# A change to a kernel

A Trainium2 kernel in Tile. Each change is traced through the code before it is run; then its result is given, and at the end why.

## The inputs

From the reference program:

~~~python
D_MODEL = 1024
BATCH = 1
SEQ = 256
DEPTH = 2
HEAD_DIM = 64
BLOCK = 128
WINDOW = 128
A_Q_HEADS = 8
A_KV_HEADS = 2
A_GROUP = A_Q_HEADS // A_KV_HEADS
B_HEADS = 4
B_V_DIM = 2 * HEAD_DIM
D_FF = 2816
RMS_EPS = 1e-6
NEG_INF = -1e30
A_Q_COLS = A_Q_HEADS * HEAD_DIM
A_KV_COLS = A_KV_HEADS * HEAD_DIM
B_QK_COLS = B_HEADS * 2 * HEAD_DIM
B_V_COLS = B_HEADS * B_V_DIM
IN_COLS = A_Q_COLS + 2 * A_KV_COLS + 2 * B_QK_COLS + B_V_COLS
MIX_WIDTH = A_Q_COLS + B_V_COLS
SPLITS = list(np.cumsum([A_Q_COLS, A_KV_COLS, A_KV_COLS, B_QK_COLS, B_QK_COLS]))
kernel_name = "hybrid_swa_sink_diffattn_alibi_macaron"
_drawn_inputs = setup_inputs
def setup_inputs(seed: int = 0) -> dict:
    key = jax.random.key(seed)
    ks = jax.random.split(key, 24)
    f32 = jnp.float32
    def nrm(k, shape, scale):
        return jax.random.normal(k, shape, f32) * scale
    def gain(k, shape):
        return 1.0 + 0.02 * jax.random.normal(k, shape, f32)
    return {
        "x": jax.random.normal(ks[0], (BATCH, SEQ, D_MODEL), f32),
        "ffn1_norm": gain(ks[1], (DEPTH, D_MODEL)),
        "ffn1_w_gate": nrm(ks[2], (DEPTH, D_MODEL, D_FF), D_MODEL ** -0.5),
        "ffn1_w_up": nrm(ks[3], (DEPTH, D_MODEL, D_FF), D_MODEL ** -0.5),
        "ffn1_w_down": nrm(ks[4], (DEPTH, D_FF, D_MODEL), D_FF ** -0.5),
        "mix_norm": gain(ks[5], (DEPTH, D_MODEL)),
        "w_in": nrm(ks[6], (DEPTH, D_MODEL, IN_COLS), D_MODEL ** -0.5),
        "sink": nrm(ks[7], (DEPTH, A_Q_HEADS), 0.5),
        "lam_q1": nrm(ks[8], (DEPTH, HEAD_DIM), 0.1),
        "lam_k1": nrm(ks[9], (DEPTH, HEAD_DIM), 0.1),
        "lam_q2": nrm(ks[10], (DEPTH, HEAD_DIM), 0.1),
        "lam_k2": nrm(ks[11], (DEPTH, HEAD_DIM), 0.1),
        "diff_subln": gain(ks[12], (DEPTH, B_V_DIM)),
        "w_out": nrm(ks[13], (DEPTH, MIX_WIDTH, D_MODEL), MIX_WIDTH ** -0.5),
        "ffn2_norm": gain(ks[14], (DEPTH, D_MODEL)),
        "ffn2_w_gate": nrm(ks[15], (DEPTH, D_MODEL, D_FF), D_MODEL ** -0.5),
        "ffn2_w_up": nrm(ks[16], (DEPTH, D_MODEL, D_FF), D_MODEL ** -0.5),
        "ffn2_w_down": nrm(ks[17], (DEPTH, D_FF, D_MODEL), D_FF ** -0.5),
        "final_norm": gain(ks[18], (D_MODEL,)),
    }
def setup_inputs(seed=0):
    import zlib
    import numpy as np
    out = dict(_drawn_inputs(seed))
    spreads = {}
    factors = {'ffn1_norm': 4.012,
     'sink': 47.0,
     'lam_q1': 2.725,
     'diff_subln': 18.475,
     'ffn2_norm': 5.64,
     'final_norm': 8.422,
     'lam_k2': 4.095}
    for name, (base, spread) in spreads.items():
        noise = np.random.default_rng([zlib.crc32(name.encode()), seed]).standard_normal(out[name].shape)
        drawn = base * np.exp(spread * noise) if base else spread * noise
        out[name] = __import__('jax').numpy.asarray(drawn.astype(out[name].dtype))
    for name, factor in factors.items():
        out[name] = (out[name] * factor).astype(out[name].dtype)
    return out
~~~

## The kernel

This version passes the check below. Lines that stand in the diff are not repeated here, as marked.

~~~python
import math
from contextlib import ExitStack
import concourse.bass as bass
import concourse.tile as tile
from concourse import mybir
from concourse.masks import make_identity
from concourse._compat import with_exitstack
F32 = mybir.dt.float32
F32R = mybir.dt.float32r
AF = mybir.ActivationFunctionType
ALU = mybir.AluOpType
P = 128
D = 1024
S = 256
DEPTH = 2
# ... lines 16 to 21 stand in the diff
BIG = 1e33
LOOK = 2
N_RAW, N_HI, N_LO = 3, 3, 3
N_S4 = 18
@with_exitstack
def trunk(ctx: ExitStack, tc: tile.TileContext, x, n1, g1, u1, d1, nm, w_in, sink,
          lq1, lk1, lq2, lk2, subln, w_out, n2, g2, u2, d2, nf, out):
    nc = tc.nc
    pe, act, dve, pool, sp = nc.tensor, nc.scalar, nc.vector, nc.gpsimd, nc.sync
    const = ctx.enter_context(tc.tile_pool(name="const", bufs=1))
    wp = ctx.enter_context(tc.tile_pool(name="wp", bufs=1))
    s4 = ctx.enter_context(tc.tile_pool(name="s4", bufs=N_S4))
    tp = ctx.enter_context(tc.tile_pool(name="tp", bufs=1))
    ps = ctx.enter_context(tc.tile_pool(name="ps", bufs=1, space=bass.MemoryType.PSUM))
    uid = [0]
    def nm_(s):
        uid[0] += 1
        return f"{s}_{uid[0]}"
    def bank():
        return ps.tile([P, 512], F32, tag="ps", bufs=8, name=nm_("ps"))
    def halves(b):
        return b.rearrange("p (a n) -> p a n", a=2)
    def blk(dt=F32R):
        return s4.tile([P, 2, 512], dt, tag="s4", name=nm_("s4"))
    def tmp(tag="tmp", bufs=5, shape=(P, 2, 256), dt=F32):
        return tp.tile(list(shape), dt, tag=tag, bufs=bufs, name=nm_(tag))
    f = lambda t: t.bitcast(F32)
    specs = []
    loaded = {}
    paired = set()
    pooled = set()
    fine = {2, 3}
    def rows(w, c0, n, k0=0, kn=None):
        kn = (w.shape[0] // P if kn is None else kn)
        return w[k0 * P:(k0 + kn) * P, c0:c0 + n].rearrange("(k p) n -> p k n", p=P)
    def plain(w, c0, n, k0=0, kn=None):
        src = rows(w, c0, n, k0, kn)
        kn = src.shape[1]
        return (kn, n, lambda t: [(t, src)])
    def emit_load(i):
        kn, n, moves = specs[i]
        raw = wp.tile([P, kn, n], F32, tag="raw", bufs=N_RAW, name=nm_("raw"))
        hi = wp.tile([P, kn, n], F32R, tag="whi", bufs=N_HI, name=nm_("whi"))
        lo = wp.tile([P, kn, n], F32R, tag="wlo", bufs=N_LO, name=nm_("wlo"))
        loaded[i] = (hi, lo)
        cuts = [0, kn // 2, kn] if i > 1 and (i not in fine or kn < 4) else [kn * j // 4 for j in range(5)]
        for dst, src in moves(raw):
            if i > 1:
                sp.dma_start(dst, src)
            else:
                for a, b in zip(cuts, cuts[1:]):
                    sp.dma_start(dst[:, a:b], src[:, a:b])
                    yield
        for a, b in zip(cuts, cuts[1:]):
            if n == D:
                views = [(t[0][:, a:b, c:c + 512], t[1][:, a:b, c:c + 512], t[2][:, a:b, c:c + 512])
                         for t in [(raw, hi, lo)] for c in (0, 512)]
            elif i not in paired:
                views = [(raw[:, a:b], hi[:, a:b], lo[:, a:b])]
            else:
                views = [(raw.rearrange("p k (s c d) -> p c k s d", s=2, c=2)[:, c, a:b],
                          hi.rearrange("p k (c s d) -> p c k s d", s=2, c=2)[:, c, a:b],
                          lo.rearrange("p k (c s d) -> p c k s d", s=2, c=2)[:, c, a:b]) for c in range(2)]
            for r_, h_, l_ in views:
                act.copy(h_, r_)
                eng = pool if i in pooled and a in cuts[2:] else dve
                eng.tensor_tensor(l_, r_, f(h_), op=ALU.subtract)
            if i < 2:
                yield
    nxt = [0, 0]
    def weights():
        i = nxt[0]
        nxt[0] += 1
        while i > 1 and nxt[1] <= min(i + LOOK, len(specs) - 1):
            for _ in emit_load(nxt[1]):
                pass
# ... lines 98 to 116 stand in the diff
            specs.append(plain(wi, c0, 256))
        specs.append(plain(wi, KA, 256))
        for c in range(2):
            def qa_moves(t, c=c, wi=wi):
                return [(t[:, :, h * P:(h + 1) * P], rows(wi, QA + h * 256 + c * P, P)) for h in range(2)]
            paired.add(len(specs))
            specs.append((KC, 256, qa_moves))
        for k0 in (0, 4):
            specs.append(plain(wi, VB, 512, k0, 4))
        pooled.update(range(mixed + 4, len(specs)))
        wo = w_out[l]
        for k0 in (4, 6):
            specs.append(plain(wo, 0, D, k0, 2))
        for k0 in (0, 2):
            def o_moves(t, k0=k0, wo=wo):
                return [(t[g * 64:g * 64 + 64], wo[g * 256 + k0 * 64:g * 256 + (k0 + 2) * 64].rearrange("(k p) n -> p k n", p=64))
# ... lines 133 to 191 stand in the diff
    pool.memset(ones, 1.0)
    mhalf = const.tile([P, 8], F32, name="mhalf")
    pool.memset(mhalf, -0.5)
    gcol = const.tile([P, NG], F32, name="gcol")
    gsl = bank()
    pe.transpose(gsl[:, 0:16], grow1, ident[:16, :16])
# ... lines 198 to 214 stand in the diff
    distA = const.tile([P, 2, S], F32, name="distA")
    qscA = const.tile([P, 4], F32, name="qscA")
    qscB = const.tile([P, 4], F32, name="qscB")
    snk = const.tile([P, DEPTH, 4, 2, 2], F32, name="snk")
    snk_in = const.tile([P, DEPTH * 8], F32, name="snk_in")
    nsnk = const.tile([P, DEPTH, 4, 2, 2], F32, name="nsnk")
    lin = const.tile([P, 4, DEPTH * 64], F32, name="lin")
    lsum = const.tile([P, 2, DEPTH], F32, name="lsum")
    lpr = const.tile([P, 2, DEPTH * 64], F32, name="lpr")
    nlam = const.tile([P, DEPTH], F32, name="nlam")
    gsub = const.tile([P, DEPTH], F32, name="gsub")
    slopeA = [2.0 ** -(h + 1) for h in range(8)]
    slopeB = [2.0 ** -(2 * (h + 1)) for h in range(4)]
    lam_init = [0.8 - 0.6 * math.exp(-0.3 * l) for l in range(DEPTH)]
    def attention_constants():
        for i, g in enumerate((nm, n2)):
            pool.dma_start(grow[i * 16:(i + 1) * 16], g.rearrange("l (k p) -> (l k) p", p=P))
        pool.dma_start(grow[32:34], subln)
        gsl = bank()
        pe.transpose(gsl[:, 0:NG - 16], grow, ident[:NG - 16, :NG - 16])
        dve.tensor_copy(gcol[:, 16:NG], gsl[:, 0:NG - 16])
        pool.iota(dist_i, pattern=[[P, 2], [-1, S]], base=0, channel_multiplier=1)
        dflat = distB.rearrange("p a b -> p (a b)")
        aflat = distA.rearrange("p a b -> p (a b)")
        dve.tensor_copy(aflat, dist_i)
        dve.scalar_tensor_tensor(dflat, in0=aflat, scalar=-1.0, in1=aflat, op0=ALU.mult, op1=ALU.max)
        dve.tensor_scalar(aflat, dflat, 128.5, BIG, op0=ALU.is_gt, op1=ALU.mult)
        dve.tensor_tensor(aflat, aflat, dflat, op=ALU.add)
        for c in range(4):
            pool.memset(qscA[0:64, c:c + 1], -0.125 / slopeA[c])
            pool.memset(qscA[64:128, c:c + 1], -0.125 / slopeA[c + 4])
            pool.memset(qscB[:, c:c + 1], -0.125 / slopeB[c])
        pool.dma_start(snk_in, sink.rearrange("l h -> (l h)").partition_broadcast(P))
        sv = snk_in.rearrange("p (l s c) -> p l c s", l=DEPTH, s=2)
        for t in range(2):
            for l in range(DEPTH):
                pool.tensor_copy(snk[:, l, :, t, :], sv[:, l])
        pool.tensor_scalar(nsnk.rearrange("p a b c d -> p (a b c d)"), snk.rearrange("p a b c d -> p (a b c d)"),
                           -1.0, 0.0, op0=ALU.mult, op1=ALU.add)
        for i, a in enumerate((lq1, lk1, lq2, lk2)):
            pool.dma_start(lin[:, i], a.rearrange("l d -> (l d)").partition_broadcast(P))
    def make_lam():
        for i in range(2):
            pool.tensor_tensor(lpr[:, i], lin[:, 2 * i], lin[:, 2 * i + 1], op=ALU.mult)
        dve.tensor_reduce(lsum.rearrange("p a b -> p (a b)"),
                          lpr.rearrange("p a (l d) -> p (a l) d", l=DEPTH), axis=mybir.AxisListType.X, op=ALU.add)
        lex = const.tile([P, 2, DEPTH], F32, name="lex")
        act.activation(lex, lsum, AF.Exp)
        dve.tensor_tensor(nlam, lex[:, 1], lex[:, 0], op=ALU.subtract)
# ... lines 264 to 284 stand in the diff
    def bc(r, n=2):
        return r.unsqueeze(1).to_broadcast([P, n, S])
    KALL = [(k, k) for k in range(KC)]
    def narrow(acc, w, j, xs, kcs, first, last):
        hi, lo = w
        for i, (wk, xk) in enumerate(kcs):
            wh = hi[:, wk, j * P:(j + 1) * P]
            wl = lo[:, wk, j * P:(j + 1) * P]
            xv = xs[xk // 2][:, xk % 2]
# ... lines 294 to 367 stand in the diff
        den_a = tmp("den_a", 1, (P, 4, 4))
        def k_finish(t, n, names):
            kt = blk()
            split(kt[:, :n], t[:, :n])
            for i in range(n):
                kbs[names[i]] = kt[:, i]
        def rmul(sl):
            t = tmp()
            dve.tensor_tensor(t, sl, bc(norm.R), op=ALU.mult)
            return t
        def q_finish(sl, sc):
            t = tmp()
            q = tp.tile([P, 2, 512], F32R, tag="q", bufs=3, name=nm_("q"))
            for i in range(2):
                dve.scalar_tensor_tensor(t[:, i], in0=sl[:, i], scalar=sc[i], in1=norm.R, op0=ALU.mult, op1=ALU.mult)
            split(q, t)
            return [q[:, 0], q[:, 1]]
        def scores(q, kb, dist, slopes, init, den):
            sl = [bank(), bank()]
            for t in range(2):
                qh, ql = slice(t * P, (t + 1) * P), slice(S + t * P, S + (t + 1) * P)
                kh, kl = slice(0, S), slice(S, 512)
                for i, (qc, kc) in enumerate(((qh, kh), (ql, kh), (qh, kl))):
                    for a in range(2):
                        pp = slice(a * 64, a * 64 + 64)
                        pe.matmul(sl[a][:, t * S:(t + 1) * S], lhsT=q[pp, qc], rhs=kb[pp, kc],
                                  start=i == 0 and t == 0, stop=i == 2 and t == 1)
            e = blk(F32)
            negm = tmp("negm", 4, (P, 4))
            for t in range(2):
                for a in range(2):
                    n = 2 * t + a
                    c = slice(a * 256, a * 256 + 256)
                    dve.tensor_tensor_reduce(out=e[:, t, c], in0=sl[a][:, t * S:(t + 1) * S], in1=dist[:, t], scale=slopes[a],
                                             scalar=init[n], op0=ALU.add, op1=ALU.min, accum_out=negm[:, n:n + 1])
                    act.activation(e[:, t, c], e[:, t, c], AF.Exp, scale=-1.0, bias=negm[:, n:n + 1],
                                   accum_out=den[:, n:n + 1])
            return e, negm
        def soft_b(h, q):
            den = den_b[:, h]
            e, _ = scores(q, kbs["b", h], distB, [slopeB[h]] * 2, [3e38] * 4, den)
            d2 = den.rearrange("p (t a) -> p a t", a=2)
            r = tmp("rc", 4, (P, 2))
            dve.reciprocal(r, d2[:, 1])
            dve.scalar_tensor_tensor(r, in0=r, scalar=nlam[:, l:l + 1], in1=d2[:, 0], op0=ALU.mult, op1=ALU.mult)
            for t in range(2):
                dve.scalar_tensor_tensor(e[:, t, 0:256], in0=e[:, t, 256:512], scalar=r[:, t:t + 1],
                                         in1=e[:, t, 0:256], op0=ALU.mult, op1=ALU.add)
            return e
        def soft_a(c, q):
            ns = nsnk[:, l, c].rearrange("p t s -> p (t s)")
            den = den_a[:, c]
            e, negm = scores(q, kbs["a"], distA, [slopeA[c], slopeA[c + 4]], [ns[:, n:n + 1] for n in range(4)], den)
            es = tmp("es", 4, (P, 4))
            dve.tensor_tensor(es, negm, snk[:, l, c].rearrange("p t s -> p (t s)"), op=ALU.add)
# ... lines 423 to 429 stand in the diff
        q1 = q_finish(ngroup(norm, weights()), [qscB[:, 2:3], qscB[:, 3:4]])
        a_b = [soft_b(0, q0[0]), soft_b(1, q0[1])]
        tkv = rmul(ngroup(norm, weights()))
        k_finish(tkv, 1, ["a"])
        a_b += [soft_b(2, q1[0]), soft_b(3, q1[1])]
        qA0 = q_finish(ngroup(norm, weights()), [qscA[:, 0:1], qscA[:, 1:2]])
        vsl = halves(bank())
        vA = tmp("vA", 1, (P, 2, P))
        for kc in range(2):
            pe.transpose(vsl[:, kc, 0:P], tkv[:, 1, kc * P:(kc + 1) * P], ident)
        act.copy(vA, vsl[:, :, 0:P])
        qA1 = q_finish(ngroup(norm, weights()), [qscA[:, 2:3], qscA[:, 3:4]])
        p_a = [soft_a(0, qA0[0]), soft_a(1, qA0[1])]
        def keys_first(pick):
            out_ = blk(F32)
            for kc in range(2):
                tsl = bank()
                for i in range(4):
                    pe.transpose(tsl[:, i * P:(i + 1) * P], pick(kc, i), ident)
                (act.copy if kc == 0 else dve.tensor_copy)(out_[:, kc], tsl)
            return out_
        def keys_first_b(hp):
            return keys_first(lambda kc, i: a_b[2 * hp + i // 2][:, i % 2, kc * P:(kc + 1) * P])
        def keys_first_a(c):
            return keys_first(lambda kc, i: p_a[c][:, i % 2, (i // 2) * 256 + kc * P:(i // 2) * 256 + (kc + 1) * P])
        aT = [keys_first_b(0)]
        vB = tp.tile([P, 2, 512], F32, tag="v", bufs=1, name=nm_("v"))
        vsl = [bank() for _ in range(2)]
        for k0 in (0, 4):
            hi, lo = weights()
            for k in range(4):
                kk = k0 + k
                xv = norm.xs[kk // 2][:, kk % 2]
                for t in range(2):
                    xh, xl = xv[:, t * P:(t + 1) * P], xv[:, S + t * P:S + (t + 1) * P]
                    pe.matmul(vsl[t], lhsT=xh, rhs=hi[:, k], start=kk == 0, stop=False)
                    pe.matmul(vsl[t], lhsT=xl, rhs=hi[:, k], start=False, stop=False)
                    pe.matmul(vsl[t], lhsT=xh, rhs=lo[:, k], start=False, stop=kk == KC - 1)
            if k0 == 0:
                p_a += [soft_a(2, qA1[0]), soft_a(3, qA1[1])]
                aT.append(keys_first_b(1))
                pT = [keys_first_a(0)]
        for t in range(2):
            act.activation(vB[:, t], vsl[t], AF.Copy, scale=norm.r[:, t:t + 1])
        for c in range(1, 4):
            pT.append(keys_first_a(c))
        oT = [blk() for _ in range(4)]
        osl = [bank() for _ in range(2)]
        for t in range(2):
            for h in range(HB):
                for kc in range(2):
                    c0 = (h % 2) * 256 + t * P
                    pe.matmul(osl[t][:, h * P:(h + 1) * P], lhsT=aT[h // 2][:, kc, c0:c0 + P],
                              rhs=vB[:, kc, h * P:(h + 1) * P], start=kc == 0, stop=kc == 1)
        oa = [bank() for _ in range(2)]
        for t in range(2):
            for c in range(4):
                for a in range(2):
                    for kc in range(2):
                        c0 = a * 256 + t * P
                        pe.matmul(oa[t][:, c * P + a * 64:c * P + a * 64 + 64], lhsT=pT[c][:, kc, c0:c0 + P],
                                  rhs=vA[:, kc, a * 64:a * 64 + 64], start=kc == 0, stop=kc == 1)
        ss = tmp("ss", 1, (P, 2, HB))
        for h in range(HB):
            for t in range(2):
                j_ = tmp("junk", 2, (P, P))
                act.activation(j_, osl[t][:, h * P:(h + 1) * P], AF.Square, accum_out=ss[:, t, h:h + 1])
        d1 = den_b.rearrange("p h (t a) -> p a t h", a=2)[:, 0]
        dd = tmp("dd", 1, (P, 2, HB))
        dve.scalar_tensor_tensor(dd, in0=d1, scalar=EPS, in1=d1, op0=ALU.mult, op1=ALU.mult)
        dve.scalar_tensor_tensor(ss, in0=ss, scalar=1.0 / P, in1=dd, op0=ALU.mult, op1=ALU.add)
        rb = tmp("rb", 1, (P, 2, HB))
        pool.tensor_tensor(rb.rearrange("p t h -> p (t h)"), ss.rearrange("p t h -> p (t h)"), mhalf, op=ALU.pow)
        on = blk(F32)
        for t in range(2):
            dve.tensor_tensor(on[:, t].rearrange("p (h d) -> p h d", h=HB), osl[t].rearrange("p (h d) -> p h d", h=HB),
                              rb[:, t].unsqueeze(2).to_broadcast([P, HB, P]), op=ALU.mult)
        ra = tmp("ra", 1, (P, 4, 4))
        dve.reciprocal(ra, den_a)
        oan = blk(F32)
        for t in range(2):
            dve.tensor_tensor(oan[:, t].rearrange("p (c a d) -> p c a d", c=4, a=2),
                              oa[t].rearrange("p (c a d) -> p c a d", c=4, a=2),
                              ra[:, :, 2 * t:2 * t + 2].unsqueeze(3).to_broadcast([P, 4, 2, 64]), op=ALU.mult)
        def turned(o):
            tsl = [bank(), bank()]
            for c in range(4):
                for t in range(2):
                    pe.transpose(tsl[c // 2][:, (c % 2) * 256 + t * P:(c % 2) * 256 + (t + 1) * P],
                                 o[:, t, c * P:(c + 1) * P], ident)
            return [halves(b) for b in tsl]
        for hp, src in enumerate(turned(on)):
            dst = oT[2 + hp]
# ... lines 523 to 620 stand in the diff
_OUTS = [((1, S, D), "float32")]
def kernel(**inputs):
    import numpy as _np
    import concourse.bacc as _bacc
    import concourse.tile as _tile
    from concourse import mybir as _mybir
    from concourse.bass_utils import run_bass_kernel_spmd as _run
    nc = _bacc.Bacc("TRN2", target_bir_lowering=False, num_devices=1)
    arrays, args = {}, []
    for name in _INS:
        a = _np.ascontiguousarray(inputs[name])
        arrays[f"in_{name}_dram"] = a
        args.append(nc.dram_tensor(f"in_{name}_dram", a.shape, _mybir.dt.from_np(a.dtype), kind="ExternalInput").ap())
    for i, (shape, dtype) in enumerate(_OUTS):
        dt = _mybir.dt.from_np(_np.dtype(dtype))
        args.append(nc.dram_tensor(f"out_{i}_dram", shape, dt, kind="ExternalOutput").ap())
    with _tile.TileContext(nc, schedule_with_timeline_sim=True) as tc:
        trunk(tc, *args)
    r = _run(nc, [arrays], core_ids=[0])
    got = tuple(r.results[0][f"out_{i}_dram"] for i in range(len(_OUTS)))
    return got[0]
~~~

## The check

Each version is built for the chip and then run in the instruction-level simulator with its race detector on. The run must end, and the outputs must be finite and agree with the reference within bounds. A version can fail by a data race, a semaphore race, a deadlock, NaN or inf, wrong values, a read of memory that it has not written, or a refusal by the build. The simulator fills memory that was never written with NaN and refuses most reads of bytes that still belong to an earlier tile. Tile gives a tile its slot at its first write; tiles of one tag take their slots in the order in which the code first writes them, while other ready work may be reordered; a deadlock over slots is found when the kernel is built.

## Change 1, to the kernel above

~~~diff
--- before.py
+++ after.py
@@ -16,6 +16,7 @@
 FF = 2816
 KC = D // P
 FC = FF // P
+NGRP = FF // 512
 HB = 4
 EPS = 1e-6
 QA, KA, VA, QB, KB, VB = 0, 512, 640, 768, 1280, 1792
@@ -98,19 +99,21 @@
             nxt[1] += 1
         return loaded.pop(i)
     for l in range(DEPTH):
-        def ffn_specs(wg, wu, wd, last):
-            for b in range(FC // 2):
-                specs.append(plain(wg[l], b * 256, 256))
-                specs.append(plain(wu[l], b * 256, 256))
-            if not last:
-                for j in range(4):
-                    for k0 in (0, 8, 16):
-                        specs.append(plain(wd[l], j * 256, 256, k0, min(8, FC - k0)))
-            else:
-                for j in range(2):
-                    for k0 in range(0, FC, 4):
-                        specs.append(plain(wd[l], j * 512, 512, k0, min(4, FC - k0)))
-        ffn_specs(g1, u1, d1, False)
+        def ffn_specs(wg, wu, wd):
+            down = lambda g, h: plain(wd[l], h * 512, 512, 4 * g, 4)
+            for k0 in (0, 4):
+                specs.extend(plain(w[l], 0, 512, k0, 4) for w in (wg, wu))
+            for g in range(1, NGRP):
+                specs.extend(plain(w[l], g * 512, 512, k0, 4) for w in (wg, wu) for k0 in (0, 4))
+                specs.extend(down(g - 1, h) for h in range(2))
+            for k0 in (0, 4):
+                def gu_moves(t, k0=k0, ws=(wg[l], wu[l])):
+                    return [(t[:, :, h * 256:h * 256 + 256], rows(w, FF - 256, 256, k0, 4)) for h, w in enumerate(ws)]
+                specs.append((4, 512, gu_moves))
+            specs.append(down(NGRP - 1, 0))
+            specs.append(plain(wd[l], 0, D, 4 * NGRP, 2))
+            specs.append(down(NGRP - 1, 1))
+        ffn_specs(g1, u1, d1)
         wi = w_in[l]
         mixed = len(specs)
         for c0 in (KB, KB + 256, QB, QB + 256):
@@ -133,59 +136,52 @@
                         for g in range(2)]
             specs.append((2, D, o_moves))
         fine.update(range(mixed + 2, len(specs)))
-        ffn_specs(g2, u2, d2, l == DEPTH - 1)
-    xt = const.tile([P, KC, S], F32, name="xt")
+        ffn_specs(g2, u2, d2)
+    xk = const.tile([P, 2, D], F32, name="xk")
     class Norm:
         def __init__(self, g0):
             self.g0, self.xs = g0, []
-            self.acc = tmp("acc", 2, (P, S))
-        def pair(self, j, spare_act=False):
+            self.ss = tmp("nss", 2, (P, 2, 4))
+        def squares(self, t, c, n):
+            j_ = tmp("junk", 2, (P, 512))
+            self.last = act.activation(j_[:, :n], xk[:, t, c:c + n], AF.Square, accum_out=self.ss[:, t, c // 256:c // 256 + 1])
+        def pair(self, j):
+            sl = halves(bank())
+            for i in range(2):
+                for t in range(2):
+                    pe.transpose(sl[:, i, t * P:(t + 1) * P], xk[:, t, (2 * j + i) * P:(2 * j + i + 1) * P], ident)
             xs = blk()
             for i in range(2):
                 g = gcol[:, self.g0 + 2 * j + i:self.g0 + 2 * j + i + 1]
-                act.activation(xs[:, i, 0:S], xt[:, 2 * j + i], AF.Identity, scale=g)
-                dve.scalar_tensor_tensor(xs[:, i, S:512], in0=xt[:, 2 * j + i], scalar=g, in1=f(xs[:, i, 0:S]),
+                act.activation(xs[:, i, 0:S], sl[:, i], AF.Identity, scale=g)
+                dve.scalar_tensor_tensor(xs[:, i, S:512], in0=sl[:, i], scalar=g, in1=f(xs[:, i, 0:S]),
                                          op0=ALU.mult, op1=ALU.subtract)
             self.xs.append(xs)
-            sq = tmp("sq", 2)
-            if spare_act:
-                pool.tensor_tensor(sq, xt[:, 2 * j:2 * j + 2], xt[:, 2 * j:2 * j + 2], op=ALU.mult)
-            else:
-                act.activation(sq, xt[:, 2 * j:2 * j + 2], AF.Square)
-            eng = dve if j == 3 else pool
-            if j == 0:
-                eng.tensor_tensor(self.acc, sq[:, 0], sq[:, 1], op=ALU.add)
-            else:
-                eng.tensor_tensor(sq[:, 0], sq[:, 0], sq[:, 1], op=ALU.add)
-                self.last = (self.last if j == 3 else None, eng.tensor_tensor(self.acc, self.acc, sq[:, 0], op=ALU.add))[j < 3]
-        def stats(self, sl):
-            for t in range(2):
-                pe.matmul(sl[:, t:t + 1], lhsT=self.acc[:, t * P:(t + 1) * P], rhs=ones[:, 0:1], start=True, stop=True)
+        def stats(self, n=512):
             ms = tmp("ms", 2, (P, 2))
-            dve.tensor_scalar(ms, sl[:, 0:2], 1.0 / D, EPS, op0=ALU.mult, op1=ALU.add)
+            dve.tensor_reduce(ms, self.ss.rearrange("p t (h q) -> p t h q", q=n // 256)[:, :, :, 0],
+                              axis=mybir.AxisListType.X, op=ALU.add)
+            dve.tensor_scalar(ms, ms, 1.0 / D, EPS, op0=ALU.mult, op1=ALU.add)
             self.r = tmp("r", 2, (P, 2))
             pool.tensor_tensor(self.r, ms, mhalf[:, 0:2], op=ALU.pow)
+            self.hr = tmp("hr", 2, (P, 2))
+            dve.tensor_scalar_mul(self.hr, self.r, 0.5)
+        def spread(self, sl):
             dg = tmp("dg", 1, (P, S))
             for t in range(2):
                 dve.tensor_scalar_mul(dg[:, t * P:(t + 1) * P], ident, self.r[:, t:t + 1])
-            pe.matmul(sl[:, S:512], lhsT=ones, rhs=dg, start=True, stop=True)
-            self.R = tmp("R", 2, (P, S))
-            act.copy(self.R, sl[:, S:512])
-            self.hR = tmp("hR", 2, (P, S))
-            act.mul(self.hR, sl[:, S:512], 0.5)
-            self.hr = tmp("hr", 2, (P, 2))
-            dve.tensor_scalar_mul(self.hr, self.r, 0.5)
+            pe.matmul(sl[:, 0:S], lhsT=ones, rhs=dg, start=True, stop=True)
+            self.R = tmp("R", 1, (P, S))
+            act.copy(self.R, sl[:, 0:S])
     NG = 6 * KC + 2
     grow1 = const.tile([16, P], F32, name="grow1")
     ident = const.tile([P, P], F32, name="ident")
     make_identity(nc, ident)
     pool.dma_start(grow1, n1.rearrange("l (k p) -> (l k) p", p=P))
-    xin = [blk(F32) for _ in range(2)]
-    xin = [xin[j // 2][:, j % 2].rearrange("p (t d) -> p t d", t=2) for j in range(4)]
     early = [emit_load(0), emit_load(1)]
     for j in range(4):
-        sp.dma_start(xin[j], x[0].rearrange("(t p) d -> p t d", p=P)[:, :, j * 256:(j + 1) * 256])
-        for e in early:
+        sp.dma_start(xk[:, :, j * 256:(j + 1) * 256], x[0].rearrange("(t p) d -> p t d", p=P)[:, :, j * 256:(j + 1) * 256])
+        for e in early * 2 if j < 2 else ():
             next(e)
     nxt[1] = 2
     ones = const.tile([P, P], F32, name="ones")
@@ -198,17 +194,15 @@
     dve.tensor_copy(gcol[:, 0:16], gsl[:, 0:16])
     norm = Norm(0)
     def take_x(k):
-        for j in ((0, 1), (2, 3), (), ())[k]:
-            take_pair(j)
-    def take_pair(j):
-        sl = halves(bank())
-        for i in range(2):
+        if k < 2:
+            for j in (2 * k, 2 * k + 1):
+                norm.pair(j)
+                for e in early * 2 if k == 0 else ():
+                    next(e)
+        else:
             for t in range(2):
-                pe.transpose(sl[:, i, t * P:(t + 1) * P], xin[j][:, t, i * P:(i + 1) * P], ident)
-        (dve.tensor_copy if j % 2 else act.copy)(xt[:, 2 * j:2 * j + 2], sl)
-        norm.pair(j, j < 3)
-        for e in early:
-            next(e)
+                for h in range(2):
+                    norm.squares(t, h * 512, 512)
     grow = const.tile([NG - 16, P], F32, name="grow")
     dist_i = const.tile([P, 512], mybir.dt.int32, name="dist_i")
     distB = const.tile([P, 2, S], F32, name="distB")
@@ -264,21 +258,15 @@
         for l in range(DEPTH):
             dve.tensor_scalar_add(nlam[:, l:l + 1], nlam[:, l:l + 1], -lam_init[l])
             dve.tensor_scalar_mul(gsub[:, l:l + 1], gcol[:, 48 + l:49 + l], 1.0 - lam_init[l])
-    def wide(acc, w, j, xs, kcs, first, last):
+    def tokens(accs, xs, w, k0, ks=range(4), first=0, last=KC - 1, tc=None):
         hi, lo = w
-        for i, (wk, xk) in enumerate(kcs):
-            wh = hi[:, wk, j * P:(j + 1) * P]
-            wl = lo[:, wk, j * P:(j + 1) * P]
-            xv = xs[xk // 2][:, xk % 2]
-            pe.matmul(acc, lhsT=wh, rhs=xv, start=first and i == 0, stop=False)
-            pe.matmul(acc[:, 0:S], lhsT=wl, rhs=xv[:, 0:S], start=False, stop=last and i == len(kcs) - 1)
-    def both(sl, n=2):
-        c = tmp()
-        t = tmp()
-        for i in range(n):
-            act.copy(c[:, i], sl[i][:, S:512])
-            dve.tensor_tensor(t[:, i], sl[i][:, 0:S], c[:, i], op=ALU.add)
-        return t
+        for k, t in (tc or [(k, t) for k in ks for t in range(2)]):
+            kk = k0 + k
+            xv = xs[kk // 2][:, kk % 2]
+            xh, xl = xv[:, t * P:(t + 1) * P], xv[:, S + t * P:S + (t + 1) * P]
+            pe.matmul(accs[t], lhsT=xh, rhs=hi[:, k], start=kk == first, stop=False)
+            pe.matmul(accs[t], lhsT=xl, rhs=hi[:, k], start=False, stop=False)
+            pe.matmul(accs[t], lhsT=xh, rhs=lo[:, k], start=False, stop=kk == (last if isinstance(last, int) else last[t]))
     def split(dst, src, scale=None):
         act.copy(dst[:, :, 0:S], src)
         dve.tensor_tensor(dst[:, :, S:512], src, f(dst[:, :, 0:S]), op=ALU.subtract)
@@ -294,74 +282,112 @@
             pe.matmul(acc, lhsT=wh, rhs=xv[:, 0:S], start=first and i == 0 and j == 0, stop=False)
             pe.matmul(acc, lhsT=wh, rhs=xv[:, S:512], start=False, stop=False)
             pe.matmul(acc, lhsT=wl, rhs=xv[:, 0:S], start=False, stop=last and i == len(kcs) - 1 and j == 1)
-    def first_groups(norm, ws, mm=None, before=None):
-        if mm is None:
-            mm, sls = wide, [[bank(), bank()] for _ in ws]
-        else:
-            sls = [halves(bank()) for _ in ws]
+    def first_groups(norm, ws):
+        sls = [halves(bank()) for _ in ws]
         for k in range(0, KC, 2):
-            if before is not None:
-                before(k // 2)
+            if k == 4:
+                norm.late()
             for w, sl in zip(ws, sls):
                 for j in range(2):
-                    mm(sl[j] if mm is wide else sl[:, j], w, j, norm.xs, KALL[k:k + 2], k == 0, k == KC - 2)
-        norm.stats(bank())
+                    narrow(sl[:, j], w, j, norm.xs, KALL[k:k + 2], k == 0, k == KC - 2)
+        norm.spread(bank())
         return sls
-    def group(norm, w):
-        sl = [bank(), bank()]
-        for j in range(2):
-            wide(sl[j], w, j, norm.xs, KALL, True, True)
-        return sl
     def ngroup(norm, w):
         sl = halves(bank())
         for j in range(2):
             narrow(sl[:, j], w, j, norm.xs, KALL, True, True)
         return sl
-    def ffn_up(norm, aside=None, before=None):
-        hT = []
-        def finish(gs, us):
-            g = both(gs)
-            dve.tensor_tensor(g, g, bc(norm.R), op=ALU.mult)
-            act.activation(g, g, AF.Silu)
-            u = both(us)
-            dve.tensor_tensor(u, u, g, op=ALU.mult)
-            h = blk()
-            split(h, u)
-            hT.append(h)
-        for b in range(FC // 2):
-            if b == 0:
-                wg = weights()
-                wu = weights()
-                gs, us = first_groups(norm, (wg, wu), before=before)
-            else:
-                gs = group(norm, weights())
-                us = group(norm, weights())
-            finish(gs, us)
-            if b == 3 and aside is not None:
+    class Residual:
+        def __init__(self, nxt, accs):
+            self.nxt, self.accs = nxt, accs
+        def add(self, h, t):
+            xv = xk[:, t, h * 512:(h + 1) * 512]
+            dve.tensor_tensor(xv, xv, self.accs[h][t], op=ALU.add)
+            self.nxt.squares(t, h * 512, 512)
+        def turn(self, h):
+            for j in (2 * h, 2 * h + 1):
+                self.nxt.pair(j)
+    def ffn(norm, aside=None, before=None, final=False):
+        def gate(acc, t):
+            g = tmp().rearrange("p a n -> p (a n)")
+            n = acc.shape[1]
+            act.activation(g[:, :n], acc, AF.Silu, scale=norm.r[:, t:t + 1])
+            return g[:, :n]
+        def up(h, acc, g, t):
+            n = acc.shape[1]
+            dve.scalar_tensor_tensor(h[:, t, :n], in0=acc, scalar=norm.hr[:, t:t + 1], in1=g, op0=ALU.mult, op1=ALU.mult)
+        def hidden(gs, us):
+            h = blk(F32)
+            for t in range(2):
+                up(h, us[t], gate(gs[t], t), t)
+            return h
+        def turn(hs, n):
+            out_ = []
+            for i in range(n):
+                sl = halves(bank())
+                for c in range(2):
+                    for t in range(2):
+                        pe.transpose(sl[:, c, t * P:(t + 1) * P], hs[:, t, (2 * i + c) * P:(2 * i + c + 1) * P], ident)
+                hb = blk()
+                split(hb, sl)
+                out_.append(hb)
+            return out_
+        accs = [[bank(), bank()] for _ in range(2)]
+        def down(hT, g, h, w):
+            tokens(accs[h], [None] * (2 * g) + hT, w, 4 * g, last=(FC - 1, 4 * (NGRP - 1) - 1) if final and h else FC - 1)
+        gs, us = [bank(), bank()], [bank(), bank()]
+        for k0 in (0, 4):
+            if before is not None:
+                before(k0 // 4)
+            elif k0 == 4:
+                norm.late()
+            ws = (weights(), weights())
+            for k in (0, 2):
+                for sl, w in zip((gs, us), ws):
+                    tokens(sl, norm.xs, w, k0, (k, k + 1))
+        if before is not None:
+            before(2)
+            norm.stats()
+        h = hidden(gs, us)
+        for g in range(1, NGRP):
+            hT = turn(h, 2)
+            gs, us = [bank(), bank()], [bank(), bank()]
+            for sl in (gs, us):
+                for k0 in (0, 4):
+                    tokens(sl, norm.xs, weights(), k0)
+            h = hidden(gs, us)
+            for hh in range(2):
+                down(hT, g - 1, hh, weights())
+            if g == 2 and aside is not None:
                 with tc.issue_after(norm.last.ins):
                     aside()
-        return hT
-    def ffn_down(norm, hT, nxt_norm):
-        for j in range(4):
-            sl = [bank(), bank()] if j < 3 else halves(bank())
-            for k0 in (0, 8, 16):
-                w = weights()
-                n = min(8, FC - k0)
-                for i in range(2):
-                    ks = [(k, k0 + k) for k in range(n)]
-                    if j < 3:
-                        wide(sl[i], w, i, hT, ks, k0 == 0, k0 == 16)
-                    else:
-                        narrow(sl[:, i], w, i, hT, ks, k0 == 0, k0 == 16)
-            if j < 3:
-                t = both(sl)
-                dve.tensor_tensor(t, t, bc(norm.hR), op=ALU.mult)
-            else:
-                t = tmp()
-                dve.tensor_tensor(t, sl, bc(norm.hR), op=ALU.mult)
-            xj = xt[:, 2 * j:2 * j + 2]
-            dve.tensor_tensor(xj, xj, t, op=ALU.add)
-            nxt_norm.pair(j)
+        hT = turn(h, 2)
+        gu = [bank(), bank()]
+        for k0 in (0, 4):
+            tokens(gu, norm.xs, weights(), k0)
+        h = hidden([b[:, 0:256] for b in gu], [b[:, 256:512] for b in gu])
+        down(hT, NGRP - 1, 0, weights())
+        hE = [None] * (2 * NGRP) + turn(h, 1)
+        wE = [t.rearrange("p k (h n) -> p h k n", h=2) for t in weights()]
+        def end(h, tc=None, acc=None, c=0):
+            tokens(accs[h] if acc is None else [acc, acc], hE, [t[:, h, :, c:c + 512 if acc is None else c + 256] for t in wE],
+                   4 * NGRP, range(2), 0, FC - 1, tc)
+        return accs, hT, end, weights
+    def ffn_close(parts, nxt):
+        accs, hT, end, w = parts
+        res = Residual(nxt, accs)
+        end(0, [(k, t) for t in range(2) for k in range(2)])
+        for t in range(2):
+            res.add(0, t)
+        tokens(accs[1], [None] * (2 * (NGRP - 1)) + hT, w(), 4 * (NGRP - 1), first=0, last=FC - 1)
+        res.turn(0)
+        end(1, [(k, t) for t in range(2) for k in range(2)])
+        for t in range(2):
+            res.add(1, t)
+        def late():
+            res.turn(1)
+            nxt.stats()
+        nxt.late = late
     def mix(l, norm, nxt_norm):
         kbs = {}
         den_b = tmp("den_b", 1, (P, HB, 4))
@@ -423,7 +449,7 @@
             act.activation(es, es, AF.Exp)
             dve.tensor_tensor(den, den, es, op=ALU.add)
             return e
-        s0, s1 = first_groups(norm, (weights(), weights()), narrow)
+        s0, s1 = first_groups(norm, (weights(), weights()))
         k_finish(rmul(s0), 2, [("b", 0), ("b", 1)])
         k_finish(rmul(s1), 2, [("b", 2), ("b", 3)])
         q0 = q_finish(ngroup(norm, weights()), [qscB[:, 0:1], qscB[:, 1:2]])
@@ -523,98 +549,87 @@
             act.activation(dst[:, :, 0:S], src, AF.Copy, scale=gsub[:, l:l + 1])
             dve.scalar_tensor_tensor(dst[:, :, S:512], in0=src, scalar=gsub[:, l:l + 1], in1=f(dst[:, :, 0:S]),
                                      op0=ALU.mult, op1=ALU.subtract)
-        pj = [halves(bank()) for _ in range(4)]
-        def out_part(k0, first, last):
-            hi, lo = [t.rearrange("p k (j n) -> p k j n", j=4) for t in weights()]
-            for j in range(4):
-                for i in range(2):
-                    narrow(pj[j][:, i], (hi[:, :, j], lo[:, :, j]), i, oT, [(k, k0 + k) for k in range(2)], first, last)
-                if last:
-                    xj = xt[:, 2 * j:2 * j + 2]
-                    dve.tensor_tensor(xj, xj, pj[j], op=ALU.add)
-                    nxt_norm.pair(j)
-        out_part(4, True, False)
+        accs = [[bank(), bank()] for _ in range(2)]
+        res = Residual(nxt_norm, accs)
+        def out_part(w, k0, h, tc=None):
+            tokens(accs[h], oT, [t.rearrange("p k (h n) -> p h k n", h=2)[:, h] for t in w], k0, range(2), 4, 3, tc)
+        w = weights()
+        for h in range(2):
+            out_part(w, 4, h)
         for cp, src in enumerate(turned(oan)):
             split(oT[cp], src)
-        out_part(6, False, False)
-        out_part(0, False, False)
-        out_part(2, False, True)
-    xk = []
-    def tokens_first():
-        for t in range(2):
-            xk.append(blk(F32))
-            sl = [bank(), bank()]
-            for c in range(KC):
-                pe.transpose(sl[c // 4][:, (c % 4) * P:(c % 4 + 1) * P], xt[:, c, t * P:(t + 1) * P], ident)
-            act.copy(xk[t][:, 0], sl[0])
-            dve.tensor_copy(xk[t][:, 1], sl[1])
-        gf = blk(F32)
-        sp.dma_start(gf.rearrange("p a n -> p (a n)"), nf.partition_broadcast(P))
-        xk.append(gf)
+        w = weights()
+        for h in range(2):
+            out_part(w, 6, h)
+        ws = [weights(), weights()]
+        by_tokens = [(k, t) for t in range(2) for k in range(2)]
+        out_part(ws[0], 0, 0)
+        out_part(ws[1], 2, 0, by_tokens)
+        for t in range(2):
+            res.add(0, t)
+        out_part(ws[0], 0, 1)
+        res.turn(0)
+        out_part(ws[1], 2, 1, by_tokens)
+        for t in range(2):
+            res.add(1, t)
+        def late():
+            res.turn(1)
+            nxt_norm.stats()
+        nxt_norm.late = late
+    fss = const.tile([P, 2, 4], F32, name="fss")
+    gf = []
+    def final_gain():
+        gf.append(blk(F32))
+        sp.dma_start(gf[0].rearrange("p a n -> p (a n)"), nf.partition_broadcast(P))
+        pool.memset(fss, 0.0)
     for l in range(DEPTH):
-        hT = ffn_up(norm, attention_constants, take_x) if l == 0 else ffn_up(norm)
+        final = l == DEPTH - 1
+        parts = ffn(norm, attention_constants, take_x) if l == 0 else ffn(norm)
         norm_m = Norm(16 + l * 8)
-        ffn_down(norm, hT, norm_m)
+        ffn_close(parts, norm_m)
         if l == 0:
             make_lam()
         norm2 = Norm(32 + l * 8)
         mix(l, norm_m, norm2)
-        hT = ffn_up(norm2, tokens_first if l == DEPTH - 1 else None)
-        if l < DEPTH - 1:
+        parts = ffn(norm2, final_gain if final else None, final=final)
+        if not final:
             norm = Norm((l + 1) * 8)
-            ffn_down(norm2, hT, norm)
-    ss = tmp("fss", 1, (P, 2, 4))
-    def close(t, j, c0, n, acc):
-        xv = xk[t][:, j, c0:c0 + n]
-        dve.scalar_tensor_tensor(xv, in0=acc, scalar=norm2.hr[:, t:t + 1], in1=xv, op0=ALU.mult, op1=ALU.add)
+            ffn_close(parts, norm)
+    def close(t, c0, n, acc):
+        xv = xk[:, t, c0:c0 + n]
+        dve.tensor_tensor(xv, acc, xv, op=ALU.add)
         jk = tmp().rearrange("p a n -> p (a n)")
-        i = 2 * j + c0 // 256
-        act.activation(jk[:, :n], xv, AF.Square, accum_out=ss[:, t, i:i + 1])
-        if n == 512:
-            pool.memset(ss[:, t, i + 1:i + 2], 0.0)
-        if j == 0:
-            pool.tensor_tensor(xv, xv, xk[2][:, 0], op=ALU.mult)
+        act.activation(jk[:, :n], xv, AF.Square, accum_out=fss[:, t, c0 // 256:c0 // 256 + 1])
+        if c0 == 0:
+            pool.tensor_tensor(xv, xv, gf[0][:, 0], op=ALU.mult)
     def finish(t):
         rf = tmp("rf", 2, (P, 1))
-        dve.tensor_reduce(rf, ss[:, t], axis=mybir.AxisListType.X, op=ALU.add)
+        dve.tensor_reduce(rf, fss[:, t], axis=mybir.AxisListType.X, op=ALU.add)
         dve.tensor_scalar(rf, rf, 1.0 / D, EPS, op0=ALU.mult, op1=ALU.add)
         pool.tensor_tensor(rf, rf, mhalf[:, 0:1], op=ALU.pow)
         ob = blk(F32)
-        act.mul(ob[:, 0], xk[t][:, 0], rf)
-        dve.scalar_tensor_tensor(ob[:, 1], in0=xk[t][:, 1], scalar=rf, in1=xk[2][:, 1], op0=ALU.mult, op1=ALU.mult)
+        act.mul(ob[:, 0], xk[:, t, 0:512], rf)
+        dve.scalar_tensor_tensor(ob[:, 1], in0=xk[:, t, 512:D], scalar=rf, in1=gf[0][:, 1], op0=ALU.mult, op1=ALU.mult)
         for j in range(2):
             sp.dma_start(out[0, t * P:(t + 1) * P, j * 512:(j + 1) * 512], ob[:, j])
-    for j in range(2):
-        flat = bank()
-        if j == 0:
-            accs = [[(0, 512, flat)], [(0, 512, bank())]]
-        else:
-            accs = [[(0, 512, flat)], [(0, 256, bank()[:, 0:256]), (256, 512, bank()[:, 0:256])]]
-        k0 = 0
-        for tiles in ([1, 1, 1, 3] if j == 1 else [1] * 6):
-            ws = [weights() for _ in range(tiles)]
-            n = min(4 * tiles, FC - k0)
-            ks = range(k0, k0 + n)
-            if k0 + n < FC:
-                order = [(kk, t, h) for kk in ks for t in range(2) for h in range(len(accs[t]))]
-            elif j == 0:
-                order = [(kk, t, h) for t in range(2) for h in range(len(accs[t])) for kk in ks]
-            else:
-                order = [(kk, 0, 0) for kk in ks] + [(kk, 1, h) for kk in ks[:-4] for h in range(2)]
-                order += [(kk, 1, h) for h in range(2) for kk in ks[-4:]]
-            for kk, t, h in order:
-                a, b, acc = accs[t][h]
-                hi, lo = [w[:, (kk - k0) % 4] for w in ws[(kk - k0) // 4]]
-                hv = hT[kk // 2][:, kk % 2]
-                hh, hl = hv[:, t * P:(t + 1) * P], hv[:, S + t * P:S + (t + 1) * P]
-                pe.matmul(acc, lhsT=hh, rhs=hi[:, a:b], start=kk == 0, stop=False)
-                pe.matmul(acc, lhsT=hl, rhs=hi[:, a:b], start=False, stop=False)
-                pe.matmul(acc, lhsT=hh, rhs=lo[:, a:b], start=False, stop=kk == FC - 1)
-                if kk == FC - 1:
-                    close(t, j, a, b - a, acc)
-                    if j == 1 and b == 512:
-                        finish(t)
-            k0 += n
+    accs, hT, end, w = parts
+    end(0, [(k, t) for t in range(2) for k in range(2)])
+    for t in range(2):
+        close(t, 0, 512, accs[0][t])
+    dve.tensor_tensor(xk[:, 1, 512:D], xk[:, 1, 512:D], accs[1][1], op=ALU.add)
+    hT = [None] * (2 * (NGRP - 1)) + hT
+    w = w()
+    tokens(accs[1], hT, w, 4 * (NGRP - 1), last=FC - 1, tc=[(k, 0) for k in range(4)])
+    end(1, [(k, 0) for k in range(2)])
+    close(0, 512, 512, accs[1][0])
+    finish(0)
+    for c in (0, 256):
+        acc = bank()[:, 0:256]
+        cols = [t[:, :, c:c + 256] for t in w]
+        tokens([None, acc], hT, cols, 4 * (NGRP - 1), first=4 * (NGRP - 1), last=FC - 1, tc=[(k, 1) for k in range(4)])
+        end(1, [(k, 1) for k in range(2)], acc, c)
+        close(1, 512 + c, 256, acc)
+    finish(1)
 _INS = ["x", "ffn1_norm", "ffn1_w_gate", "ffn1_w_up", "ffn1_w_down", "mix_norm", "w_in", "sink",
         "lam_q1", "lam_k1", "lam_q2", "lam_k2", "diff_subln", "w_out",
         "ffn2_norm", "ffn2_w_gate", "ffn2_w_up", "ffn2_w_down", "final_norm"]
~~~

### Trace

1. Hunks in order.
- `NGRP = FF // 512` = 5, with FC = 22 and KC = 8.
- `ffn_specs`: new order and shapes of weight chunks, tags raw/whi/wlo.
- The residual is held as `xk` [P,2,1024] const, in place of `xt` and `xin`. `Norm` gets `ss` (tag nss), `squares`, a transposing `pair`, and `stats`/`spread`; tag R drops to one buffer.
- Start-up DMAs and the stepping of `early`; `take_x`.
- `tokens` replaces `wide`/`both`; `first_groups` loses its options.
- `Residual`, `ffn` and `ffn_close` are new: PSUM tag ps, s4, tmp.
- `mix`: `out_part` goes by tokens.
- Tail: `fss`, `final_gain`, `close`, `finish`, and split accumulators.

2. Does the order of specs match the order of `weights()`? Group 0 appends (gate k0=0, up 0, gate 4, up 4); `ws = (weights(), weights())` per k0 takes exactly that. For g=1..4: gate 0, gate 4, up 0, up 4, then down(g-1,0) and down(g-1,1); `for sl in (gs, us): for k0 in (0, 4)` and `for hh in range(2)` agree. At the end come two gate/up halves, down(4,0), the [2,1024] chunk and down(4,1); these are taken by `gu`, `down(hT, NGRP - 1, 0, ...)`, `wE`, and `w()`. The generators inside `extend` are consumed at once, so `k0` and `g` are current. Rows: 4·4+4 = 20, and 20+2 = 22 = FC. Columns FF-256 = 2560..2815 follow the 5·512 of the groups. All chunks are 8 KiB per partition. They match.

3. Do the `early` generators run out or leave chunks unconverted? Specs 0 and 1 have kn=4 and one move, so each has 4 DMA yields and 4 conversion yields. The x loop steps each twice for j=0 and j=1, which gives 4 DMAs. `take_x(0)` steps each twice after pair 0 and pair 1, which gives 4 conversions. Eight steps meet eight yields, so there is no StopIteration and all of hi/lo is written before `tokens` reads it. `weights()` at i=2 then emits 2, 3 and 4; loads 3 and 4 need the slots of 0 and 1, whose last reads stand earlier in the code.

4. Could three weight slots lock up where chunks are held longer? In `mix`, `ws = [weights(), weights()]` takes i and i+1, and the second call emits i+3, which needs slot i. Its last reader is `out_part(ws[0], 0, 1)`. The work before that needs i+1 (already converted), oT and accs, nothing after the conversion of i+3. In `ffn_close`, `wE` = B is read by `end(1, ...)` after `w()` = B+1 has emitted B+3. Between them `res.turn(0)` puts transposes on PE; these take two banks. accs[0] has been freed by `res.add(0, t)`, and only accs[1] need stay held, so PE does not depend on ACT work behind the conversion of B+3. No cycle.

5. PSUM tag ps, eight banks. `accs` is created before `gs, us`, but its slots come with the first write in `down` at g=1. Order there: 4 banks for group 0, 2 for `turn`, 4 for gs/us, then 4 accs. The two turn banks and the first two new banks need group 0's four plus four others; the rest wait for `hidden` and `split`, which read only earlier matmuls. Middle trip g=3: 4 accs held, `turn` 2, gs/us 4; the last two need the turn banks back, which `split` frees. The last group asks for 2+2+1. `late()` in the next ffn needs pair banks beside gs/us 4; the old accs[1] are freed by `res.add(1, t)`. At the tail the two `bank()[:, 0:256]` find free banks. It closes.

6. Accumulation flags. `down` starts at kk=0 in g=0, on each of four banks; kk=1..21 add. `end` passes first=0 with kk=20,21, so it never restarts, and stops at 21. The Trainium skill says a `first_mm` clears bits over its whole bank; each accs bank holds one 512-column group, so nothing else is cleared. `out_part` uses first=4 and last=3 in the order 4,5,6,7,0,1,2,3: start once, stop at the end, for both h and t.

7. The final split of accs[1][1]. `last=(FC - 1, 4 * (NGRP - 1) - 1)` gives 21 for t=0 and 15 for t=1; group g=3 reaches kk=15 and stops. That sum is added to `xk[:, 1, 512:D]`. Then per half a fresh acc starts at kk=16 (first=16), runs 16..19, and `end(1, ..., acc, c)` adds 20 and 21. Index check: `[None] * 8 + hT` serves 16//2 = 8 and 9; hE has ten None and one tile for 20//2 = 10. The slice `c:c + 512 if acc is None else c + 256` binds as c+512 or c+256. Every kk is added once.

8. Unwritten bytes? `squares` with n=512 writes ss columns 0 and 2 only; `stats` takes `(h q)` with q=2 and index 0, that is columns 0 and 2. `fss` is zeroed in `final_gain` at g=2 of the last ffn, then columns 0,2 (t=0) and 0,2,3 (t=1) are written, and `finish` reads all four. The last `h` holds 256 columns and `turn(h, 1)` reads 0..255. gcol 16.. is written by `attention_constants` at g=2, before `norm_m.pair`. Clean.

9. Are r and late set before use? In layer 0, `before(2)` and `norm.stats()` precede `hidden`. Otherwise `norm.late()` runs at k0=4, or at k=4 in `first_groups`, just before pairs 2 and 3 are read; `spread` comes after and gives R. `norm.last` is an ACT instruction; `issue_after` adds edges only for that engine, and neither aside traces ACT work.

10. Values. gate = silu(r·acc); `up` gives acc·(r/2)·gate, so the 0.5 and both norm factors sit in h, and `res.add` adds unscaled. In `mix` the output adds unscaled, as before. The three hi/lo products remain. `pair` transposes xk columns (2j+i)·128; for h=0, pairs 0 and 1 cover 0..511, which is the half just added.

11. Legality. `pair`, `split`, `up` and `res.add` each take one PSUM tensor on DVE, within the skill's limit of one. GpSimd touches only ms, fss, gf and xk in SBUF. Matmul outputs are at most 512 fp32. Transposes are fp32 into fp32 banks.

12. Space and other tags. junk grows to 2·2 KiB (+3 KiB); acc (2), sq (4), hR (2) and one R (1) go, so usage falls. s4 in the ffn: xs 4, h 2, hT 4, gf 1, below 18; the eleven-tile hT is gone. Removed names `wide`, `both`, `group`, `xt` and `xin` have no remaining user. R with one buffer is read only inside `mix`. `tc` is shadowed only in `tokens`, `end` and `out_part`, which do not use the context.

13. Weighing: no fault was met. The riskiest access is the fresh half-bank acc for t=1 in the tail, closed by `first=4 * (NGRP - 1)` together with the earlier add of `accs[1][1]`; next comes the longer hold on `wE`, closed in step 4. The forecast is a pass, with residual doubt over slot scheduling.

Verdict before the run: it passes the check (chance of passing: 88 in 100).

### Result

The version passed the check. It also gave the right result on a Trainium2 chip.

## Why change 1 passed

A near version read memory that it had not written, or went out of bounds:

~~~text
RuntimeError: Attempt to read data for sbuf tensor whi_2_80 (id: 10) accessed memory that's uninitialized
~~~

From that version to this one:

~~~diff
--- before.py
+++ after.py
@@ -182,5 +182,5 @@
     for j in range(4):
         sp.dma_start(xk[:, :, j * 256:(j + 1) * 256], x[0].rearrange("(t p) d -> p t d", p=P)[:, :, j * 256:(j + 1) * 256])
-        for e in early:
+        for e in early * 2 if j < 2 else ():
             next(e)
     nxt[1] = 2
@@ -198,5 +198,5 @@
             for j in (2 * k, 2 * k + 1):
                 norm.pair(j)
-                for e in early:
+                for e in early * 2 if k == 0 else ():
                     next(e)
         else:
@@ -342,6 +342,8 @@
             elif k0 == 4:
                 norm.late()
-            for sl in (gs, us):
-                tokens(sl, norm.xs, weights(), k0)
+            ws = (weights(), weights())
+            for k in (0, 2):
+                for sl, w in zip((gs, us), ws):
+                    tokens(sl, norm.xs, w, k0, (k, k + 1))
         if before is not None:
             before(2)
~~~

The easiest place to break was the first weight chunk of layer 0. Specs 0 and 1 are loaded by generators with four DMA yields and four conversion yields, and each conversion fills one k row of `hi` and `lo`. `take_x(0)` must have run every conversion before `tokens` reads rows 0 to 3 at k0=0. Here the x loop steps each generator 2·2 = 4 times, all DMAs. Then `for e in early * 2 if k == 0 else ():` steps each twice after pair 0 and twice after pair 1: four conversions, so all rows are written.

The near version also made eight steps, but with `for e in early:` only two conversions fell in `take_x(0)`. The other two came in `take_x(1)`, after `tokens(sl, norm.xs, weights(), k0)` had walked k over 0..3. Rows 2 and 3 were unwritten, and the message says `whi_2_80` "accessed memory that's uninitialized". By the code's counter, the first generator's names are `raw_1`, `whi_2` and `wlo_3`, so `whi_2` is most likely spec 0's `hi`. The rule fits the check and the message: the bytes of `hi` and `lo` that a matmul reads must be written by code that stands before the read. The x-loop change and the k-pair interleave were not run alone; by count, four conversions in `take_x(0)` suffice.

The trace in hindsight. The forecast was right. Step 3 decided it: "take_x(0) steps each twice after pair 0 and pair 1, which gives 4 conversions", so all rows precede the first read. That is where the near version failed.

Step 11 is false: "GpSimd touches only ms, fss, gf and xk". The changed code also has it read `mhalf`, write `self.r` and read and write `rf`; all are in SBUF, so legality holds. Step 6's "kk=1..21 add" on each of four banks is false for the final `accs[1][1]`, which stops at 15, as step 7 states. Step 13 ranked the tail and `wE` riskiest and left out the start-up.

The pass settles the slot-scheduling doubt for this build. Step 12's claim of no remaining users can be checked.

To carry over. When a chunk's conversion is stepped by a generator between other work and its consumer is reordered to read whole chunks, count the steps made before the first read, not just the total against the yields.
